# A change to a kernel

A Trainium2 kernel in Tile for eight cores. Each change is traced through the code before it is run; then its result is given, and at the end why.

## The inputs

From the reference program:

~~~python
D_MODEL = 1024
BATCH = 1
SEQ = 2048
DEPTH = 2
N_MIXERS = 3
BLOCK = 128
NORM_EPS = 1e-6
SB_HEADS = 16
SB_HEAD_DIM = 64
SB_WIDTH = SB_HEADS * SB_HEAD_DIM
MLA_HEADS = 8
MLA_NOPE_DIM = 128
MLA_ROPE_DIM = 64
MLA_QK_DIM = MLA_NOPE_DIM + MLA_ROPE_DIM
MLA_V_DIM = 128
MLA_Q_RANK = 256
MLA_KV_RANK = 128
MLA_WIDTH = MLA_HEADS * MLA_V_DIM
ROPE_THETA = 10000.0
SWA_HEADS = 16
SWA_KV_HEADS = 4
SWA_GROUP = SWA_HEADS // SWA_KV_HEADS
SWA_HEAD_DIM = 64
SWA_WINDOW = 128
SWA_WIDTH = SWA_HEADS * SWA_HEAD_DIM
kernel_name = 'hybrid_sb_mla_swa_gated_trunk'
_drawn_inputs = setup_float32
def setup_float32(seed: int = 0) -> dict:
    key = jax.random.key(0)
    ks = jax.random.split(key, 24)
    sb_in = 4 * SB_WIDTH
    mla_in = MLA_Q_RANK + MLA_KV_RANK + MLA_ROPE_DIM + MLA_WIDTH
    swa_in = SWA_WIDTH + 2 * SWA_KV_HEADS * SWA_HEAD_DIM + SWA_WIDTH
    return {
        'x': jax.random.normal(ks[0], (BATCH, SEQ, D_MODEL), jnp.float32),
        'l0_norm': _gain(ks[1], D_MODEL),
        'l0_w_in': _dense(ks[2], D_MODEL, sb_in),
        'l0_w_out': _dense(ks[3], SB_WIDTH, D_MODEL),
        'l1_norm': _gain(ks[4], D_MODEL),
        'l1_w_in': _dense(ks[5], D_MODEL, mla_in),
        'l1_q_a_norm': _gain(ks[6], MLA_Q_RANK),
        'l1_w_uq': _dense(ks[7], MLA_Q_RANK, MLA_HEADS * MLA_QK_DIM),
        'l1_kv_a_norm': _gain(ks[8], MLA_KV_RANK),
        'l1_w_ukv': _dense(ks[9], MLA_KV_RANK, MLA_HEADS * (MLA_NOPE_DIM + MLA_V_DIM)),
        'l1_q_head_norm': _gain(ks[10], MLA_QK_DIM),
        'l1_k_head_norm': _gain(ks[11], MLA_QK_DIM),
        'l1_w_out': _dense(ks[12], MLA_WIDTH, D_MODEL),
        'l2_norm': _gain(ks[13], D_MODEL),
        'l2_w_in': _dense(ks[14], D_MODEL, swa_in),
        'l2_q_head_norm': _gain(ks[15], SWA_HEAD_DIM),
        'l2_k_head_norm': _gain(ks[16], SWA_HEAD_DIM),
        'l2_sinks': 0.5 * jax.random.normal(ks[17], (SWA_HEADS,), jnp.float32),
        'l2_w_out': _dense(ks[18], SWA_WIDTH, D_MODEL),
        'l3_norm': _gain(ks[19], D_MODEL),
        'l3_w_in': _dense(ks[20], D_MODEL, sb_in),
        'l3_w_out': _dense(ks[21], SB_WIDTH, D_MODEL),
    }
def setup_float32(seed=0):
    import zlib
    import numpy as np
    out = dict(_drawn_inputs(seed))
    spreads = {}
    factors = {'l0_norm': 4.636,
     'l1_norm': 8.0,
     'l1_q_a_norm': 8.0,
     'l1_kv_a_norm': 8.0,
     'l1_q_head_norm': 8.0,
     'l1_k_head_norm': 8.0}
    for name, (base, spread) in spreads.items():
        noise = np.random.default_rng([zlib.crc32(name.encode()), seed]).standard_normal(out[name].shape)
        drawn = base * np.exp(spread * noise) if base else spread * noise
        out[name] = __import__('jax').numpy.asarray(drawn.astype(out[name].dtype))
    for name, factor in factors.items():
        out[name] = (out[name] * factor).astype(out[name].dtype)
    return out
def setup_inputs():
    return {k: jnp.asarray(v).astype(jnp.bfloat16) for k, v in setup_float32(0).items()}
~~~

## The kernel

This version passes the check below. Parts that the changes do not touch are left out, as marked.

~~~python
import math
import numpy as np
import ml_dtypes
import concourse.bass as bass
from concourse import mybir
AF = mybir.ActivationFunctionType
OP = mybir.AluOpType
AX = mybir.AxisListType
BF = mybir.dt.bfloat16
F16 = mybir.dt.float16
F32 = mybir.dt.float32
I32 = mybir.dt.int32
GROUPS = [list(range(8))]
S = 2048
D = 1024
# ... lines 16 to 22 left out
class _Off:
    def __init__(self, t, lo):
        self.t, self.lo = t, lo
    def __getitem__(self, idx):
        a, b, c = idx
        return self.t[a, b, c.start - self.lo:c.stop - self.lo]
def _consts():
    ident = np.eye(128, dtype=np.float32)
# ... lines 31 to 33 left out
    ones = np.ones((128, 128), np.float32)
    sel = np.zeros((128, 128), np.float32)
    sel[:64] = 1.0
    fold = np.tile(np.eye(64, dtype=np.float32), (2, 2))
    c = np.concatenate([ident, tri, neg8, ones, sel, fold], axis=1)
    half = 32
    inv = (10000.0 ** (-np.arange(half, dtype=np.float32) / half)).astype(np.float32)
    ang = inv[:, None] * np.arange(S, dtype=np.float32)[None, :]
    cos, sin = np.cos(ang), np.sin(ang)
    cs = np.concatenate([cos, cos, -sin, sin], axis=0).astype(np.float32)
    causal = np.where(i[None, :] <= i[:, None], 0.0, -1.0e9).astype(np.float32)
    dif = np.eye(128, dtype=np.float32) - np.eye(128, k=-1, dtype=np.float32)
# ... lines 46 to 60 stand in the diff
    out = outs[0]
# ... lines 62 to 67 stand in the diff
         tc.sbuf_pool(name="act", bufs=1) as act, \
         tc.sbuf_pool(name="wk", bufs=2) as wk, \
# ... lines 70 to 91 stand in the diff
                in_=ins["l0_w_in"][:, bass.ds(pid * 128 + j * 1024, 128)].rearrange("(k p) f -> p k f", p=128))
        identf = cst.tile([128, 128], F32, name="identf")
        c64 = cst.tile([128, 1], F16, name="c64")
        nc.vector.memset(c64[:], 0.5)
        onesf = cst.tile([128, 128], F32, name="onesf")
        nc.gpsimd.memset(onesf[:], 1.0)
        def rstd(dst, ssq, dim, shape, extra=1.0):
            xs = wk.tile(shape, F32, name=f"nx{len(cnt)}", tag=f"nx{shape[1]}", bufs=1)
            t = wk.tile(shape, F32, name=f"nt{len(cnt)}", tag=f"nt{shape[1]}", bufs=1)
            cnt.append(0)
            nc.vector.tensor_scalar(xs[:], ssq, 1.0 / dim, EPS, OP.mult, OP.add)
            nc.vector.tensor_scalar(dst.bitcast(I32), xs[:].bitcast(I32), -0.5, 1597463007.0, OP.mult, OP.add)
            for it in range(2):
                nc.vector.scalar_tensor_tensor(t[:], dst, -0.5, dst, OP.mult, OP.mult)
# ... lines 106 to 111 stand in the diff
        for a in range(2):
            junk = lp.tile([128, D], BF, name=f"junk{a}", tag="L")
            nc.scalar.activation(junk[:], xn[a][:], AF.Square, accum_out=s0[:, a:a + 1])
# ... lines 115 to 129 stand in the diff
        sg = act.tile([128, S], F16, name="sg")
        v = act.tile([128, 16, 128], F16, name="v")
        dv = act.tile([128, 20, 128], F16, name="dv")
# ... lines 133 to 146 stand in the diff
            for n, (j, dst) in enumerate(((0, qT), (1, kT), (3, sg))):
                pp = pm.tile([128, 512], F32, name=f"pj{c}{j}", tag="mm")
                for k in range(8):
                    nc.tensor.matmul(pp[:], w0[:, k, j * 128:(j + 1) * 128], xT[:, :, k, :], start=(k == 0), stop=(k == 7))
                    if k == 3:
                        yield
                nc.vector.tensor_copy(dst[:, cs], pp[:])
                yield
            pv = pm.tile([128, 4, 128], F32, name=f"pv{c}", tag="mm")
            for t in range(4):
                for k in range(8):
                    for e in range(2):
                        nc.tensor.matmul(pv[e * 64:(e + 1) * 64, t, :], xT[:, t * 2 + e, k, :], w0[:, k, 256:384],
                                         start=(k == 0), stop=(k == 7), skip_group_check=True)
                if t == 1:
                    yield
            nc.vector.tensor_copy(v[:, c * 4:c * 4 + 4, :], pv[:])
            yield
            if c == 0:
                nc.gpsimd.memset(v0n[:], 0.0)
                nc.vector.tensor_scalar(v0n[0:1, :], v[0:1, 0, :], -1.0, None, OP.mult)
                pb = pm.tile([128, 128], F32, name="pb", tag="mm")
                nc.tensor.matmul(pb[:], ones, v0n[:], start=True, stop=True)
                nc.vector.tensor_copy(v0b[:], pb[:])
            lo = 4 * c - 1 if c else 0
            for part in range(2 if c else 1):
                if part:
                    pd = pm.tile([128, 128], F32, name=f"pd{c}1", tag="mm")
                    blocks = [4 * c - 1]
                else:
                    pd = pm.tile([128, 4, 128], F32, name=f"pd{c}0", tag="mm")
                    blocks = range(4 * c, 4 * c + 4)
                for b in blocks:
                    dst = pd[:] if part else pd[:, b - 4 * c, :]
                    end = b == 4 * c + 3
                    nc.tensor.matmul(dst, dif, v[:, b, :], start=True, stop=end)
                    if not end:
                        nc.tensor.matmul(dst, nxt, v[:, b + 1, :], start=False, stop=True)
                if part:
                    nc.vector.tensor_copy(dv[:, c * 5 - 1, :], pd[:])
                else:
                    nc.vector.tensor_copy(dv[:, c * 5:c * 5 + 4, :], pd[:])
# ... lines 189 to 194 stand in the diff
                lt = L[c, j]
                for tb in range(max(0, j - 4 * c), 4):
                    for h in range(2):
                        nc.tensor.matmul(C[:, j, tb, h:h + 1], lt[:, h, tb * 128:(tb + 1) * 128], ones[:, 0:1], start=True, stop=True)
            for j in range(4 * c + 3, -1, -1):
                lo = max(0, j - 4 * c) * 128
                ts = slice(c * 512 + lo, (c + 1) * 512)
                z = pz.tile([128, 2, 512], F32, name=f"za{c}_{j}", tag="z")
                for h in range(2):
# ... lines 204 to 210 stand in the diff
                if j >= 4 * c:
                    blk = lt[:, :, lo:lo + 128]
                    nc.gpsimd.affine_select(out=blk, in_=blk, pattern=[[0, 2], [1, 128]], compare_op=OP.is_gt, fill=0.0,
                                            base=0, channel_multiplier=-1)
                L[c, j] = lt
                if j + 2 <= 4 * c + 3:
                    colsum(j + 2)
# ... lines 218 to 224 stand in the diff
                nc.vector.tensor_tensor(cum[:, j + 1, lo:4, :], cum[:, j + 2, lo:4, :], C[:, j + 1, lo:4, :], OP.add)
# ... lines 226 to 240 stand in the diff
                o = po.tile([128, 4, 2, 64], F32, name=f"o{c}_{j}", tag="o")
                jc, ji = j // 4, j % 4
                slot = jc * 5 + (3 if i == 3 else 4 if ji == 3 else ji)
                for tb in range(lo, 4):
                    for h in range(2):
                        nc.tensor.matmul(o[:, tb, h, :], at[:, h, tb * 128:(tb + 1) * 128], dv[:, slot, h * 64:(h + 1) * 64],
                                         start=True, stop=True)
# ... lines 248 to 255 stand in the diff
                z = pz.tile([128, 2, 512], F32, name=f"zb{c}_{j}", tag="z")
                lt = L.pop((c, j))
                for h in range(2):
                    nc.tensor.matmul(z[:, h, lo:512], tri, lt[:, h, lo:512], start=True, stop=True)
                at = wk.tile([128, 2, 512], F16, name=f"at{c}_{j}", tag="at", bufs=3)
                nc.scalar.activation(at[:, :, lo:512], z[:, :, lo:512], AF.Exp)
                if i >= 0:
                    blk = at[:, :, lo:lo + 128]
                    nc.gpsimd.affine_select(out=blk, in_=blk, pattern=[[0, 2], [1, 128]], compare_op=OP.is_gt, fill=0.0,
                                            base=0, channel_multiplier=-1)
# ... lines 266 to 297 stand in the diff
        gqa = cst.tile([128, 2], BF, name="gqa")
        gkva = cst.tile([128, 1], BF, name="gkva")
        g1 = cst.tile([128, 8], BF, name="g1")
        gn = cst.tile([128, 1], F32, name="gn")
        K = {}
        def hold(dst, srct):
            nc.gpsimd.tensor_copy(dst, srct)
        def load_small():
            uq = ins["l1_w_uq"][:, :].rearrange("(k p) f -> p k f", p=128)
            nc.sync.dma_start(out=wq[:, :, 0:192], in_=uq)
            nc.sync.dma_start(out=wq[:, :, 192:224], in_=uq[:, :, 160:192])
# ... lines 309 to 328 left out
            nc.gpsimd.tensor_tensor(gn[:], K["gqn"][:], K["gkn"][:], OP.mult)
            for c in range(2):
                nc.gpsimd.tensor_scalar(csk[:, c, :], csk[:, c, :], K["gkr"][:, 0:1], None, OP.mult)
        def load_wo(dst, name):
            for q in range(4):
                nc.sync.dma_start(out=dst[:, 2 * q:2 * q + 2, :],
                                  in_=ins[name][256 * q:256 * q + 256, :].rearrange("(k p) f -> p k f", p=128))
        def load_w1():
            wi = ins["l1_w_in"][:, :].rearrange("(k p) f -> p k f", p=128)
            nc.sync.dma_start(out=w1[:, :, 0:448], in_=wi[:, :, 0:448])
            nc.sync.dma_start(out=w1[:, :, 448:480], in_=wi[:, :, 416:448])
# ... lines 340 to 357 stand in the diff
                pp = pm.tile([128, 4, 128], F32, name=f"op{C}{m2}", tag="mm")
                for m in range(4):
                    mm = m2 * 4 + m
                    nc.tensor.matmul(pp[:, m, :], xr[:, C, mm * 128:(mm + 1) * 128], ident, start=True, stop=False)
                    for k in range(8):
# ... lines 363 to 371 stand in the diff
            yield
            r1 = wk.tile([128, 128], F32, name=f"r1{C}", tag="r1", bufs=1)
            rstd(r1[:], ps[:], D, [128, 128])
            pay = wk.tile([128, 5, 128], F16, name=f"pay{C}", tag="pay", bufs=1)
            pl = pm.tile([128, 4, 128], F32, name=f"pl{C}", tag="mm")
            for m in range(4):
                for k in range(8):
# ... lines 379 to 388 stand in the diff
            nc.tensor.matmul(ps2[:, 1, :], ones, sq2[:, 2, :], start=True, stop=False)
            nc.tensor.matmul(ps2[:, 1, :], ones, sq2[:, 2, :], start=False, stop=True)
            nc.tensor.matmul(ps2[:, 2, :], sel, sq2[:, 3, :], start=True, stop=True)
            nc.vector.tensor_scalar(pay[:, 4, :], ps2[:, 2, :], 1.0 / 64, None, OP.mult)
            r2 = wk.tile([128, 256], F32, name=f"r2{C}", tag="r2", bufs=1)
            rstd(r2[:], ps2[:, 0:2, :].rearrange("p a b -> p (a b)"), 256, [128, 256])
            for m in range(2):
                nc.vector.scalar_tensor_tensor(pay[:, m, :], lat[:, m, :], gqa[:, m:m + 1], r2[:, 0:128], OP.mult, OP.mult)
            nc.vector.scalar_tensor_tensor(pay[:, 2, :], lat[:, 2, :], gkva[:, 0:1], r2[:, 128:256], OP.mult, OP.mult)
            kc = wk.tile([128, 128], F16, name=f"kc{C}", tag="kc", bufs=1)
            nc.vector.tensor_tensor(kc[:], lat[:, 3, :], csk[:, C, :], OP.mult)
            pk = pm.tile([128, 128], F32, name=f"pk{C}", tag="mm")
            nc.tensor.matmul(pk[:], fold, kc[:], start=True, stop=True)
# ... lines 402 to 418 stand in the diff
            gt = G[C]
# ... lines 420 to 438 stand in the diff
                s1 = wk.tile([128, 512], BF, name=f"s1{c}", tag="th")
                nc.scalar.activation(s1[:], pn[:], AF.Square)
                nc.vector.tensor_scalar(qn[:, cs], pn[:], gn[:, 0:1], None, OP.mult)
                pr = pm.tile([128, 512], F32, name=f"pr{c}", tag="mm")
                for k in range(2):
                    nc.tensor.matmul(pr[:], wq[:, k, 128:256], lat(k), start=(k == 0), stop=(k == 1))
                s2 = wk.tile([128, 512], BF, name=f"s2{c}", tag="sl")
                nc.scalar.activation(s2[:], pr[:], AF.Square)
                nc.vector.scalar_tensor_tensor(qr[:, cs], pr[:], K["gqr"][:, 0:1], csq[:], OP.mult, OP.mult)
                yield
                ps = pm.tile([128, 4], F32, name=f"psq{c}", tag="mm")
# ... lines 450 to 455 left out
                pk = pm.tile([128, 512], F32, name=f"pkn{c}", tag="mm")
                nc.tensor.matmul(pk[:], wkv[:, 0:128], lat(2), start=True, stop=True)
                s3 = wk.tile([128, 512], BF, name=f"s3{c}", tag="th")
                nc.scalar.activation(s3[:], pk[:], AF.Square)
                kt = wk.tile([128, 512], F32, name=f"kt{c}", tag="tmp", bufs=3)
                nc.vector.tensor_copy(kt[:], pk[:])
                ps2 = pm.tile([128, 4], F32, name=f"psk{c}", tag="mm")
# ... lines 463 to 468 left out
                prk = pm.tile([128, 512], F32, name=f"prk{c}", tag="mm")
                for t in range(4):
                    dgk = wk.tile([128, 128], F32, name=f"dgk{c}{t}", tag="dgk")
                    nc.vector.tensor_scalar(dgk[:], identf[:], rkc[:, t:t + 1], None, OP.mult)
                    nc.tensor.matmul(prk[:, t * 128:(t + 1) * 128], onesf[:], dgk[:], start=True, stop=True)
                nc.vector.tensor_tensor(kn[:, cs], kt[:], prk[:], OP.mult)
                nc.vector.tensor_tensor(kr[:, cs].rearrange("p (a b) -> p a b", a=4), lat(3),
                                        prk[:].rearrange("p (a b) -> p a b", a=4), OP.mult)
                yield
                pv = pm.tile([128, 4, 128], F32, name=f"pvm{c}", tag="mm")
                for t in range(4):
# ... lines 480 to 590 stand in the diff
~~~

## The check

Each version is built for the chip and then run in the instruction-level simulator with its race detector on. The run must end, and the outputs must be finite and agree with the reference within bounds. A version can fail by a data race, a semaphore race, a deadlock, NaN or inf, wrong values, a read of memory that it has not written, or a refusal by the build. The simulator fills memory that was never written with NaN and refuses most reads of bytes that still belong to an earlier tile. Tile gives a tile its slot at its first write; tiles of one tag take their slots in the order in which the code first writes them, while other ready work may be reordered; a deadlock over slots is found when the kernel is built. The race detector takes semaphore waits and drains, with what follows from them, as order. Queue order serves between TensorE's matmuls and transposes, except in the row-tile case below; on another engine it does not order a compute instruction's write after an earlier compute instruction's read, whatever the distance. It also counts as data races, when nothing orders them, two engines on one PSUM bank and 32-partition quadrant, reads included; two matmuls from different row tiles of one tiling mode into one bank and quadrant; and two Pool instructions in which different Q7 cores both read or both write the same 16 partitions, the cores being counted from each operand's start partition. A wait on an engine's compute instruction covers its earlier compute instructions. Most reads of SBUF or PSUM bytes last written under another tensor's name are refused, padding included.

## Change 1, to the kernel above

~~~diff
--- before.py
+++ after.py
@@ -46,15 +46,23 @@
     nxt = np.zeros((128, 128), np.float32)
     nxt[0, 127] = -1.0
     return np.concatenate([c, causal, dif, nxt], axis=1).astype(ml_dtypes.bfloat16), cs
-def _mix(main, filler, n):
-    for _ in main:
-        for _ in range(n):
-            if next(filler, StopIteration) is StopIteration:
-                break
-def _run(*gens):
-    for g in gens:
-        for _ in g:
-            pass
+class _Fill:
+    def __init__(self):
+        self.gens = []
+    def add(self, *gens):
+        self.gens.extend(gens)
+    def step(self, n=1):
+        while n and self.gens:
+            try:
+                next(self.gens[0])
+                n -= 1
+            except StopIteration:
+                self.gens.pop(0)
+    def drain(self):
+        self.step(10 ** 9)
+def _space(n):
+    for _ in range(n):
+        yield
 def kernel(tc, ins, outs):
     nc = tc.nc
     x = ins["x"]
@@ -62,6 +70,7 @@
     c_np, cs_np = _consts()
     c_dram = nc.inline_tensor(c_np)
     cs_dram = nc.inline_tensor(cs_np)
+    csh_dram = nc.inline_tensor(cs_np.astype(np.float16))
     pid = nc.sync.partition_id()
     with tc.sbuf_pool(name="cst", bufs=1) as cst, \
          tc.sbuf_pool(name="wp", bufs=1) as wp, \
@@ -70,22 +79,26 @@
          tc.sbuf_pool(name="lp", bufs=13) as lp, \
          tc.psum_pool(name="pz", bufs=2) as pz, \
          tc.psum_pool(name="pm", bufs=2) as pm, \
-         tc.psum_pool(name="po", bufs=2) as po:
+         tc.psum_pool(name="po", bufs=2) as po, \
+         tc.manual_schedule():
+        warm = cst.tile([128, 2], F32, name="warm")
+        nc.vector.memset(warm[:], 0.0)
+        nc.scalar.activation(warm[:, 0:1], warm[:, 1:2], AF.Softplus)
         xn = []
         for a in range(2):
             t = lp.tile([128, D], BF, name=f"xn{a}", tag="L")
             for b in range(2):
                 nc.sync.dma_start(out=t[b * 64:(b + 1) * 64, :], in_=x[0, bass.ds(pid * 64 + (2 * a + b) * 512, 64), :])
             xn.append(t)
-        gbc = wk.tile([128, D], BF, name="gbc", tag="lat", bufs=1)
-        nc.gpsimd.dma_start(gbc[:], ins["l0_norm"][:].partition_broadcast(128))
+        g0 = cst.tile([128, 8], BF, name="g0")
+        nc.sync.dma_start(g0[:], ins["l0_norm"][:].rearrange("(k p) -> p k", p=128))
         cb = cst.tile([128, 9 * 128], BF, name="cb")
         nc.sync.dma_start(cb[:], c_dram[:, :])
         ident, tri, ones, sel, fold = (cb[:, 0:128], cb[:, 128:256], cb[:, 384:512], cb[:, 512:640], cb[:, 640:768])
         causal = cb[:, 768:896]
         dif = cb[:, 896:1024]
         nxt = cb[:, 1024:1152]
-        w0 = wp.tile([128, 8, 512], BF, name="w0")
+        w0 = wp.tile([128, 8, 512], BF, name="w0", tag="w0")
         for j in (0, 1, 3, 2):
             nc.sync.dma_start(
                 out=w0[:, :, j * 128:(j + 1) * 128],
@@ -106,6 +119,14 @@
                 nc.vector.tensor_tensor(t[:], t[:], xs[:], OP.mult)
                 nc.vector.scalar_tensor_tensor(dst, t[:], 1.5, dst, OP.add, OP.mult)
         cnt = []
+        x01 = wp.tile([128, 2, 8, 8, 64], F16, name="x01", tag="x01")
+        x23 = wp.tile([128, 2, 8, 8, 64], F16, name="x23", tag="x23")
+        xc = [x01[:, 0], x01[:, 1], x23[:, 0], x23[:, 1]]
+        def gather_x(c):
+            with tc.collective(replica_groups=GROUPS, shared_outs=[xc[c]], sems=1) as cc:
+                (r,) = cc.sems
+                inc = cc.remote_dma_broadcast_einops(xc[c], xh[:, :, c * 64:(c + 1) * 64], remote_sem=r, repeat="R p k t -> S p R k t")
+                cc.wait_inc(r, inc, acquire=[xc[c]])
         xh = wk.tile([128, 8, 256], F16, name="xh", tag="sq1", bufs=1)
         s0 = wk.tile([128, 2], F32, name="s0", tag="s0", bufs=1)
         r0 = wk.tile([128, 2], F32, name="r0", tag="r0", bufs=1)
@@ -115,15 +136,16 @@
         for a in range(2):
             rstd(r0[:, a:a + 1], s0[:, a:a + 1], D, [128, 1])
             t = lp.tile([128, D], F16, name=f"xs{a}", tag="L")
-            nc.vector.scalar_tensor_tensor(t[:], xn[a][:], r0[:, a:a + 1], gbc[:], OP.mult, OP.mult)
+            nc.vector.tensor_scalar(t[:], xn[a][:], r0[:, a:a + 1], None, OP.mult)
             for q in range(2):
                 pp = pm.tile([128, 4, 128], F32, name=f"xt{a}{q}", tag="mm")
                 for k in range(4):
                     kk = q * 4 + k
                     nc.tensor.matmul(pp[:, k, :], t[:, kk * 128:(kk + 1) * 128], ident, start=True, stop=True)
-                eng = nc.scalar.copy if q else nc.vector.tensor_copy
-                eng(xh[:, q * 4:q * 4 + 4, a * 128:(a + 1) * 128], pp[:])
-        x1 = act.tile([128, 2, 8, 128], F16, name="x1")
+                qs = slice(q * 4, q * 4 + 4)
+                nc.vector.tensor_tensor(xh[:, qs, a * 128:(a + 1) * 128], pp[:], g0[:, qs].unsqueeze(2).to_broadcast([128, 4, 128]), OP.mult)
+            gather_x(2 * a)
+            gather_x(2 * a + 1)
         x1g = wk.tile([128, 8, 128], F16, name="x1g", bufs=1)
         qT = act.tile([128, S], F16, name="qT")
         kT = act.tile([128, S], F16, name="kT")
@@ -133,14 +155,6 @@
         v0n = act.tile([128, 128], F16, name="v0n")
         v0b = act.tile([128, 128], F32, name="v0b")
         og = act.tile([128, S], F16, name="og")
-        xc = {}
-        def gather_x(c):
-            dst = wp.tile([128, 8, 8, 64], F16, name=f"xc{c}", tag="xc", bufs=2)
-            with tc.collective(replica_groups=GROUPS, shared_outs=[dst[:]], sems=1) as cc:
-                (r,) = cc.sems
-                inc = cc.remote_dma_broadcast_einops(dst[:], xh[:, :, c * 64:(c + 1) * 64], remote_sem=r, repeat="R p k t -> S p R k t")
-                cc.wait_inc(r, inc, acquire=[dst[:]])
-            xc[c] = dst
         def proj0(c):
             cs = slice(c * 512, (c + 1) * 512)
             xT = xc[c]
@@ -189,6 +203,9 @@
             yield
         L = {}
         W = {}
+        A = {}
+        TH = {}
+        OA = {}
         def phase_a(c):
             C = po.tile([128, 16, 4, 2], F32, name=f"C{c}", tag="o")
             def colsum(j):
@@ -204,7 +221,7 @@
                     hp = slice(h * 64, h * 64 + 64)
                     nc.tensor.matmul(z[:, h, lo:512], kT[hp, j * 128:(j + 1) * 128], qT[hp, ts], start=True, stop=True)
                 if lo:
-                    lt = _Off(lp.tile([128, 2, 512 - lo], F16, name=f"L{c}_{j}", tag=f"L{lo}", bufs=1), lo)
+                    lt = _Off(lp.tile([128, 2, 512 - lo], F16, name=f"L{c}_{j}", tag=f"L{lo}", bufs=2), lo)
                 else:
                     lt = lp.tile([128, 2, 512], F16, name=f"L{c}_{j}", tag="L")
                 nc.scalar.activation(lt[:, :, lo:512], z[:, :, lo:512], AF.Softplus, scale=0.125)
@@ -218,7 +235,7 @@
                 yield
             colsum(1)
             colsum(0)
-            cum = wk.tile([128, 17, 4, 2], F32, name=f"cum{c}", tag="cum", bufs=1)
+            cum = wk.tile([128, 17, 4, 2], F32, name=f"cum{c}", tag="cum", bufs=2)
             nc.gpsimd.memset(cum[:, 0:4 * c + 5], 0.0)
             for j in range(4 * c + 2, -2, -1):
                 lo = max(0, j + 1 - 4 * c)
@@ -226,15 +243,16 @@
             W[c] = cum
             yield
         def phase_b(c):
-            cs = slice(c * 512, (c + 1) * 512)
-            w = wk.tile([128, 17, 4, 2], F32, name=f"w{c}", tag="w", bufs=1)
-            acc = wk.tile([128, 4, 2, 64], F32, name=f"acc{c}", tag="acc", bufs=1)
+            w = wk.tile([128, 17, 4, 2], F32, name=f"w{c}", tag="w", bufs=2)
+            acc = [wk.tile([128, 4, 2, 64], F32, name=f"acc{c}{e}", tag=f"acc{e}", bufs=1) for e in range(2)]
+            A[c] = acc
             pend = []
             def setup():
+                nc.gpsimd.memset(acc[1][:], 0.0)
                 nc.scalar.activation(w[:, 0:4 * c + 5], W[c][:, 0:4 * c + 5], AF.Exp, scale=-1.0)
-                nc.vector.tensor_tensor(acc[:], v0b[:].rearrange("p (h d) -> p h d", h=2).unsqueeze(1).to_broadcast([128, 4, 2, 64]),
+                nc.vector.tensor_tensor(acc[0][:], v0b[:].rearrange("p (h d) -> p h d", h=2).unsqueeze(1).to_broadcast([128, 4, 2, 64]),
                                         w[:, 0].unsqueeze(3).to_broadcast([128, 4, 2, 64]), OP.mult)
-                nc.vector.tensor_tensor(acc[:], acc[:], v[:, 4 * c:4 * c + 4, :].rearrange("p t (h d) -> p t h d", h=2), OP.add)
+                nc.vector.tensor_tensor(acc[0][:], acc[0][:], v[:, 4 * c:4 * c + 4, :].rearrange("p t (h d) -> p t h d", h=2), OP.add)
             def av(j, at):
                 i = j - 4 * c
                 lo = max(0, i)
@@ -248,8 +266,8 @@
                 tmp = wk.tile([128, 4, 2, 64], F32, name=f"tm{c}_{j}", tag="tmp", bufs=3)
                 nc.vector.tensor_tensor(tmp[:, lo:4], o[:, lo:4], w[:, j + 1, lo:4, :].unsqueeze(3).to_broadcast([128, 4 - lo, 2, 64]),
                                         OP.mult)
-                eng = nc.vector if j % 3 == 2 else nc.gpsimd
-                eng.tensor_tensor(acc[:, lo:4], acc[:, lo:4], tmp[:, lo:4], OP.add)
+                e = 0 if j % 3 == 2 or j == 0 else 1
+                (nc.vector, nc.gpsimd)[e].tensor_tensor(acc[e][:, lo:4], acc[e][:, lo:4], tmp[:, lo:4], OP.add)
             for j in range(4 * c + 3, -1, -1):
                 i = j - 4 * c
                 lo = max(0, i) * 128
@@ -266,32 +284,44 @@
                 if j == 4 * c + 3:
                     setup()
                 pend.append((j, at))
-                if len(pend) > 1:
+                if len(pend) > 2:
                     av(*pend.pop(0))
                 yield
             av(*pend.pop(0))
             th = wk.tile([128, 512], F16, name=f"th{c}", tag="th")
-            nc.scalar.activation(th[:], sg[:, cs], AF.Tanh, scale=0.5)
+            nc.scalar.activation(th[:], sg[:, c * 512:(c + 1) * 512], AF.Tanh, scale=0.5)
+            TH[c] = th
+            yield
+            av(*pend.pop(0))
+        def finish_b(c):
+            cs = slice(c * 512, (c + 1) * 512)
+            acc = A[c]
             sl = wk.tile([128, 512], F16, name=f"sl{c}", tag="sl")
-            nc.vector.scalar_tensor_tensor(sl[:], th[:], 1.0, sg[:, cs], OP.add, OP.mult)
-            ah = wk.tile([128, 4, 128], F16, name=f"ah{c}", tag="ah", bufs=1)
-            nc.vector.tensor_copy(ah[:], acc[:].rearrange("p t h d -> p t (h d)"))
-            ot = po.tile([128, 4, 128], F32, name=f"ot{c}", tag="o")
+            nc.vector.scalar_tensor_tensor(sl[:], TH[c][:], 1.0, sg[:, cs], OP.add, OP.mult)
+            yield
+            ah = wk.tile([128, 4, 128], F16, name=f"ah{c}", tag="ah", bufs=2)
+            nc.vector.tensor_tensor(ah[:], acc[0][:].rearrange("p t h d -> p t (h d)"), acc[1][:].rearrange("p t h d -> p t (h d)"), OP.add)
+            yield
+            ot = pm.tile([128, 4, 128], F32, name=f"ot{c}", tag="mm")
             for t in range(4):
                 nc.tensor.matmul(ot[:, t, :], ah[:, t, :], ident, start=True, stop=True)
             nc.vector.scalar_tensor_tensor(og[:, cs], ot[:].rearrange("p t f -> p (t f)"), 0.5, sl[:], OP.mult, OP.mult)
-            yield
-        def exchange(name, src, dt=F16, rearrange=None, repeat=None, shape=None, bufs=1):
-            dst = wp.tile(shape, dt, name=name, tag="xc", bufs=2) if name[:2] in ("ya", "la") else \
-                act.tile(shape, dt, name=name, tag="x" + {"ob": "oa"}.get(name[:2], name[:2]), bufs=bufs)
-            with tc.collective(replica_groups=GROUPS, shared_outs=[dst[:]], sems=1) as cc:
+            if c % 2:
+                C = c // 2
+                OA[C] = exchange(f"oa{C}", og[:, C * 1024:(C + 1) * 1024].rearrange("p (s f) -> p s f", s=8),
+                                 rearrange="R p S f -> S p R f", shape=[128, 8, 128])
+            yield
+        def exchange(name, src, dt=F16, rearrange=None, repeat=None, shape=None, dst=None, tag=None, bufs=1):
+            if dst is None:
+                dst = wp.tile(shape, dt, name=name, tag=tag or "x" + name[:2], bufs=bufs)[:]
+            with tc.collective(replica_groups=GROUPS, shared_outs=[dst], sems=1) as cc:
                 (r,) = cc.sems
-                inc = cc.remote_dma_broadcast_einops(dst[:], src, remote_sem=r, rearrange=rearrange, repeat=repeat)
-                cc.wait_inc(r, inc, acquire=[dst[:]])
+                inc = cc.remote_dma_broadcast_einops(dst, src, remote_sem=r, rearrange=rearrange, repeat=repeat)
+                cc.wait_inc(r, inc, acquire=[dst])
             return dst
         wq = wp.tile([128, 2, 256], BF, name="wq")
         wkv = wp.tile([128, 256], BF, name="wkv")
-        w1 = wp.tile([128, 8, 1536], BF, name="w1")
+        w1 = wp.tile([128, 8, 1536], BF, name="w1", tag="w1")
         xr = act.tile([128, 2, D], BF, name="xr")
         wo0 = wp.tile([128, 8, D], BF, name="wo0", tag="wo")
         csk = cst.tile([128, 2, 128], F32, name="csk")
@@ -340,18 +370,19 @@
             nc.sync.dma_start(out=w1[:, :, 480:512], in_=wi[:, :, 384:416])
             for q in range(4):
                 nc.sync.dma_start(out=w1[:, :, 512 + 256 * q:768 + 256 * q], in_=wi[:, :, 448 + 256 * q:704 + 256 * q])
-        qn = act.tile([128, S], F16, name="qn")
-        qr = act.tile([128, S], F16, name="qr")
-        kn = act.tile([128, S], F16, name="kn")
-        kr = act.tile([128, S], F16, name="kr")
-        vm = act.tile([128, 16, 128], F16, name="vm")
         gm = og
         X = {}
         G = {}
+        def late_tiles():
+            nonlocal x1, vm, qn, qr, kn, kr
+            t = wp.tile([128, 4096], F16, name="late", tag="w0")
+            x1 = t[:, 0:2048].rearrange("p (c m t) -> p c m t", c=2, m=8)
+            vm = t[:, 2048:4096].rearrange("p (b f) -> p b f", b=16)
+            t = wp.tile([128, 4, 2048], F16, name="qk", tag="x23")
+            qn, qr, kn, kr = (t[:, i] for i in range(4))
+        x1 = vm = qn = qr = kn = kr = None
         def mla_in(C):
-            oa = exchange(f"oa{C}", og[:, C * 1024:(C + 1) * 1024].rearrange("p (s f) -> p s f", s=8),
-                          rearrange="R p S f -> S p R f", shape=[128, 8, 128])
-            yield
+            oa = OA[C]
             sq = wk.tile([128, 8, 128], BF, name=f"sq1{C}", tag="sq1", bufs=1)
             for m2 in range(2):
                 ms = slice(m2 * 4, m2 * 4 + 4)
@@ -363,9 +394,12 @@
                         nc.tensor.matmul(pp[:, m, :], wo0[:, k, mm * 128:(mm + 1) * 128], oa[:, k, :], start=False, stop=(k == 7))
                     if m % 2:
                         yield
-                nc.vector.tensor_copy(x1[:, C, ms, :], pp[:])
-                nc.gpsimd.tensor_tensor(x1g[:, ms], x1[:, C, ms], g1[:, ms].unsqueeze(2).to_broadcast([128, 4, 128]), OP.mult)
-                nc.vector.tensor_tensor(sq[:, ms], x1[:, C, ms], x1[:, C, ms], OP.mult)
+                (nc.scalar.copy if C else nc.vector.tensor_copy)(x1[:, C, ms, :], pp[:])
+                nc.vector.tensor_tensor(x1g[:, ms], pp[:], g1[:, ms].unsqueeze(2).to_broadcast([128, 4, 128]), OP.mult)
+                if C:
+                    nc.scalar.activation(sq[:, ms], pp[:], AF.Square)
+                else:
+                    nc.gpsimd.tensor_tensor(sq[:, ms], x1[:, C, ms], x1[:, C, ms], OP.mult)
             ps = pm.tile([128, 128], F32, name=f"ssq1{C}", tag="mm")
             for k in range(8):
                 nc.tensor.matmul(ps[:], ones, sq[:, k, :], start=(k == 0), stop=(k == 7))
@@ -379,10 +413,22 @@
                     nc.tensor.matmul(pl[:, m, :], w1[:, k, m * 128:(m + 1) * 128], x1g[:, k, :], start=(k == 0), stop=(k == 7))
                 if m % 2:
                     yield
+            gt = wk.tile([128, 8, 128], F16, name=f"gt{C}", tag="sq1", bufs=1)
+            def gates(m2):
+                pg = pm.tile([128, 4, 128], F32, name=f"pg{C}{m2}", tag="mm")
+                for m in range(4):
+                    mm = m2 * 4 + m
+                    for k in range(8):
+                        nc.tensor.matmul(pg[:, m, :], w1[:, k, 512 + mm * 128:512 + (mm + 1) * 128], x1g[:, k, :],
+                                         start=(k == 0), stop=(k == 7))
+                    if m % 2:
+                        yield
+                nc.vector.tensor_tensor(gt[:, m2 * 4:m2 * 4 + 4, :], pg[:], r1[:].unsqueeze(1).to_broadcast([128, 4, 128]), OP.mult)
             lat = wk.tile([128, 4, 128], F32, name=f"lat{C}", tag="lat", bufs=1)
             nc.vector.tensor_tensor(lat[:], pl[:], r1[:].unsqueeze(1).to_broadcast([128, 4, 128]), OP.mult)
             sq2 = wk.tile([128, 4, 128], BF, name=f"sq2{C}", tag="sq2", bufs=1)
             nc.vector.tensor_tensor(sq2[:], lat[:], lat[:], OP.mult)
+            yield from gates(0)
             ps2 = pm.tile([128, 3, 128], F32, name=f"ssq2{C}", tag="mm")
             nc.tensor.matmul(ps2[:, 0, :], ones, sq2[:, 0, :], start=True, stop=False)
             nc.tensor.matmul(ps2[:, 0, :], ones, sq2[:, 1, :], start=False, stop=True)
@@ -402,17 +448,7 @@
             nc.vector.tensor_copy(pay[:, 3, :], pk[:])
             X[C] = exchange(f"la{C}", pay[:], repeat="R p f t -> S p R f t", shape=[128, 8, 5, 128])
             yield
-            gt = wk.tile([128, 8, 128], F16, name=f"gt{C}", tag="sq1", bufs=1)
-            for m2 in range(2):
-                pg = pm.tile([128, 4, 128], F32, name=f"pg{C}{m2}", tag="mm")
-                for m in range(4):
-                    mm = m2 * 4 + m
-                    for k in range(8):
-                        nc.tensor.matmul(pg[:, m, :], w1[:, k, 512 + mm * 128:512 + (mm + 1) * 128], x1g[:, k, :],
-                                         start=(k == 0), stop=(k == 7))
-                    if m % 2:
-                        yield
-                nc.vector.tensor_tensor(gt[:, m2 * 4:m2 * 4 + 4, :], pg[:], r1[:].unsqueeze(1).to_broadcast([128, 4, 128]), OP.mult)
+            yield from gates(1)
             G[C] = gt
             yield
         def mla_gate(C):
@@ -420,19 +456,23 @@
             tt = wk.tile([128, 8, 128], F16, name=f"tt{C}", tag="lat", bufs=1)
             nc.scalar.activation(tt[:], gt[:], AF.Tanh, scale=0.5)
             nc.vector.scalar_tensor_tensor(gt[:], tt[:], 1.0, gt[:], OP.add, OP.mult)
-            G[C] = exchange(f"ga{C}", gt[:], rearrange="R p S f -> S p R f", shape=[128, 8, 128])
+            G[C] = exchange(f"ga{C}", gt[:], rearrange="R p S f -> S p R f", shape=[128, 8, 128], bufs=2)
         sc = 1.0 / math.sqrt(192.0)
         rqc = act.tile([128, 16], F32, name="rqc")
         def mla_up(C):
             la = X[C]
+            cq = []
+            for n in range(2):
+                t = wk.tile([128, 512], F16, name=f"csq{C}{n}", tag="csq", bufs=2)
+                nc.sync.dma_start(t[:], csh_dram[:, (2 * C + n) * 512:(2 * C + n + 1) * 512])
+                cq.append(t)
             for n in range(2):
                 rs = slice(n * 4, n * 4 + 4)
                 c = C * 2 + n
                 cs = slice(c * 512, (c + 1) * 512)
                 def lat(f):
                     return la[:, rs, f, :]
-                csq = wk.tile([128, 512], F32, name=f"csq{c}", tag="csq", bufs=1)
-                nc.sync.dma_start(csq[:], cs_dram[:, cs])
+                csq = cq[n]
                 pn = pm.tile([128, 512], F32, name=f"pn{c}", tag="mm")
                 for k in range(2):
                     nc.tensor.matmul(pn[:], wq[:, k, 0:128], lat(k), start=(k == 0), stop=(k == 1))
@@ -480,111 +520,159 @@
                     nc.tensor.matmul(pv[:, t, :], la[:, n * 4 + t, 2, :], wkv[:, 128:256], start=True, stop=True)
                 nc.vector.tensor_copy(vm[:, c * 4:c * 4 + 4, :], pv[:])
                 yield
-        def mla_attn(tb):
-            ga = G[tb // 8]
+        P = {}
+        def attn_s(tb, u):
             n = (tb + 1) * 128
             ts = slice(tb * 128, (tb + 1) * 128)
-            nt = (n + 1023) // 1024
-            zs = []
-            mx = wk.tile([128, 2], F32, name=f"mx{tb}", tag="mx")
-            for u in range(nt):
-                w = min(1024, n - u * 1024)
+            w = min(1024, n - u * 1024)
+            if u == 0:
+                P[tb] = (wk.tile([128, 2], F32, name=f"nm{tb}", tag="nm", bufs=3), wk.tile([128, 2], F32, name=f"sm{tb}", tag="sm", bufs=3), [])
+            nm, sm, p = P[tb]
+            if n <= 512:
+                z = pm.tile([128, 512], F32, name=f"s{tb}_{u}", tag="mm")
+            else:
                 z = pz.tile([128, 1024], F32, name=f"s{tb}_{u}", tag="z")
-                for b in range(0, w, 512):
-                    e = min(512, w - b)
-                    ks = slice(u * 1024 + b, u * 1024 + b + e)
-                    last = u * 1024 + b + e == n
-                    nc.tensor.matmul(z[:, b:b + e], qn[:, ts], kn[:, ks], start=True, stop=False)
-                    nc.tensor.matmul(z[:, b:b + e], qr[:, ts], kr[:, ks], start=False, stop=not last)
-                    if last:
-                        nc.tensor.matmul(z[:, b + e - 128:b + e], ident, causal, start=False, stop=True)
-                nc.vector.reduce_max(mx[:, u:u + 1], z[:, 0:w], axis=AX.X)
-                zs.append((z, w))
-            nm = wk.tile([128, 1], F32, name=f"nm{tb}", tag="nm")
+            for b in range(0, w, 512):
+                e = min(512, w - b)
+                ks = slice(u * 1024 + b, u * 1024 + b + e)
+                last = u * 1024 + b + e == n
+                nc.tensor.matmul(z[:, b:b + e], qn[:, ts], kn[:, ks], start=True, stop=False)
+                nc.tensor.matmul(z[:, b:b + e], qr[:, ts], kr[:, ks], start=False, stop=not last)
+                if last:
+                    nc.tensor.matmul(z[:, b + e - 128:b + e], ident, causal, start=False, stop=True)
+            mx = wk.tile([128, 1], F32, name=f"mx{tb}{u}", tag="mx")
+            nc.vector.reduce_max(mx[:], z[:, 0:w], axis=AX.X)
+            nc.vector.tensor_scalar(nm[:, u:u + 1], mx[:], rqc[:, tb:tb + 1], -1.0, OP.mult, OP.mult)
+            pu = lp.tile([128, 1024], F16, name=f"p{tb}_{u}", tag="L")
+            p.append(pu)
+            nc.scalar.activation(pu[:, 0:w], z[:, 0:w], AF.Exp, bias=nm[:, u:u + 1], scale=rqc[:, tb:tb + 1],
+                                 accum_out=sm[:, u:u + 1])
+        def attn_n(tb):
+            nm, sm, p = P[tb]
+            nt = len(p)
+            rs = wk.tile([128, 2], F32, name=f"rs{tb}", tag="rs")
+            dg = [wk.tile([128, 128], F16, name=f"dg{tb}{u}", tag="dg", bufs=4) for u in range(nt)]
             if nt == 2:
-                nc.vector.tensor_tensor(mx[:, 0:1], mx[:, 0:1], mx[:, 1:2], OP.max)
-            nc.vector.tensor_scalar(nm[:], mx[:, 0:1], rqc[:, tb:tb + 1], -1.0, OP.mult, OP.mult)
-            p = [lp.tile([128, 1024], F16, name=f"p{tb}_{u}", tag="L") for u in range(nt)]
-            sm = wk.tile([128, 2], F32, name=f"sm{tb}", tag="sm")
-            for u, (z, w) in enumerate(zs):
-                nc.scalar.activation(p[u][:, 0:w], z[:, 0:w], AF.Exp, bias=nm[:, 0:1], scale=rqc[:, tb:tb + 1],
-                                     accum_out=sm[:, u:u + 1])
-            rs = wk.tile([128, 1], F32, name=f"rs{tb}", tag="rs")
-            if nt == 2:
-                nc.vector.tensor_tensor(rs[:], sm[:, 0:1], sm[:, 1:2], OP.add)
-                nc.vector.reciprocal(rs[:], rs[:])
+                nt_ = wk.tile([128, 1], F32, name=f"nn{tb}", tag="nn")
+                f = wk.tile([128, 2], F32, name=f"f{tb}", tag="f")
+                nc.vector.tensor_tensor(nt_[:], nm[:, 0:1], nm[:, 1:2], OP.min)
+                nc.scalar.activation(f[:], nm[:], AF.Exp, bias=nt_[:, 0:1], scale=-1.0)
+                nc.vector.tensor_tensor(sm[:], sm[:], f[:], OP.mult)
+                nc.vector.tensor_tensor(rs[:, 0:1], sm[:, 0:1], sm[:, 1:2], OP.add)
+                nc.vector.reciprocal(rs[:, 0:1], rs[:, 0:1])
+                for u in range(2):
+                    nc.vector.tensor_scalar(dg[u][:], ident, f[:, u:u + 1], rs[:, 0:1], OP.mult, OP.mult)
             else:
-                nc.vector.reciprocal(rs[:], sm[:, 0:1])
-            dg = wk.tile([128, 128], F16, name=f"dg{tb}", tag="dg")
-            nc.vector.tensor_scalar(dg[:], ident, rs[:, 0:1], None, OP.mult)
+                nc.vector.reciprocal(rs[:, 0:1], sm[:, 0:1])
+                nc.vector.tensor_scalar(dg[0][:], ident, rs[:, 0:1], None, OP.mult)
+            P[tb] = (p, dg)
+        def attn_av(tb):
+            p, dg = P.pop(tb)
+            nt = len(p)
+            ga = G[tb // 8]
+            ts = slice(tb * 128, (tb + 1) * 128)
             pt = [lp.tile([128, 8, 128], F16, name=f"pt{tb}_{u}", tag="L") for u in range(nt)]
             nb = tb + 1
+            o = po.tile([128, 128], F32, name=f"om{tb}", tag="o")
+            def av(b0):
+                for b in range(b0, min(nb, b0 + 4)):
+                    nc.tensor.matmul(o[:], vm[:, b, :], pt[b // 8][:, b % 8, :], start=(b == 0), stop=(b == nb - 1))
             for b0 in range(0, nb, 4):
                 b1 = min(nb, b0 + 4)
                 pp = pm.tile([128, 4, 128], F32, name=f"tp{tb}_{b0}", tag="mm")
                 for b in range(b0, b1):
-                    nc.tensor.matmul(pp[:, b - b0, :], p[b // 8][:, (b % 8) * 128:(b % 8 + 1) * 128], dg[:], start=True, stop=True)
-                eng = nc.scalar.copy if (b0 // 4) % 2 else nc.vector.tensor_copy
+                    nc.tensor.matmul(pp[:, b - b0, :], p[b // 8][:, (b % 8) * 128:(b % 8 + 1) * 128], dg[b // 8][:], start=True, stop=True)
+                eng = nc.vector.tensor_copy if (b0 // 4) % 3 == 0 else nc.scalar.copy
                 eng(pt[b0 // 8][:, b0 % 8:b0 % 8 + b1 - b0, :], pp[:, 0:b1 - b0, :])
-            o = po.tile([128, 128], F32, name=f"om{tb}", tag="o")
-            for b in range(nb):
-                nc.tensor.matmul(o[:], vm[:, b, :], pt[b // 8][:, b % 8, :], start=(b == 0), stop=(b == nb - 1))
+                if b0:
+                    av(b0 - 4)
+                if b0 % 8 == 4:
+                    yield
+            av((nb - 1) // 4 * 4)
             nc.vector.scalar_tensor_tensor(gm[:, ts], o[:], 0.5, ga[:, tb % 8, :], OP.mult, OP.mult)
+            yield
+        def attn(tbs):
+            prev = None
+            for tb in tbs:
+                for u in range(tb // 8 + 1):
+                    attn_s(tb, u)
+                    yield
+                if prev is not None:
+                    yield from attn_av(prev)
+                attn_n(tb)
+                prev = tb
+            yield from attn_av(prev)
         def mla_out(C):
             oa = exchange(f"ob{C}", gm[:, C * 1024:(C + 1) * 1024].rearrange("p (s f) -> p s f", s=8),
-                          rearrange="R p S f -> S p R f", shape=[128, 8, 128])
+                          rearrange="R p S f -> S p R f", shape=[128, 8, 128], tag="xoa")
+            yield
+            yb = wp.tile([128, 2, 8, 512], BF, name=f"yb{C}", tag=("wo", "w1")[C])
             for n in range(2):
                 pp = pm.tile([128, 512], F32, name=f"fo{C}{n}", tag="mm")
+                for m in range(4):
+                    nc.tensor.matmul(pp[:, m * 128:(m + 1) * 128], x1[:, C, n * 4 + m, :], ident, start=(m == 0), stop=False)
                 for k in range(8):
-                    nc.tensor.matmul(pp[:], oa[:, k, :], wo1[:, k, n * 512:(n + 1) * 512], start=(k == 0), stop=False)
-                for m in range(4):
-                    nc.tensor.matmul(pp[:, m * 128:(m + 1) * 128], x1[:, C, n * 4 + m, :], ident, start=False, stop=(m == 3))
-                y = wk.tile([128, 512], BF, name=f"y{C}{n}", tag="y", bufs=1)
+                    nc.tensor.matmul(pp[:], oa[:, k, :], wo1[:, k, n * 512:(n + 1) * 512], start=False, stop=(k == 7))
+                    if k == 3:
+                        yield
+                y = wk.tile([128, 512], BF, name=f"y{C}{n}", tag="ah", bufs=2)
                 nc.vector.tensor_copy(y[:], pp[:])
-                ya = exchange(f"ya{C}{n}", y[:], dt=BF, repeat="R p f -> S p R f", shape=[128, 8, 512], bufs=2)
+                ya = exchange(f"ya{C}{n}", y[:], dt=BF, repeat="R p f -> S p R f", dst=yb[:, n])
                 nc.sync.dma_start(out=out[0, C * 1024:(C + 1) * 1024, n * 512:(n + 1) * 512].rearrange("(r p) f -> p r f", p=128),
-                                  in_=ya[:])
+                                  in_=ya)
+                yield
         id_dram = nc.inline_tensor(np.eye(128, dtype=np.float32))
-        gather_x(0)
-        gather_x(1)
-        _run(proj0(0))
-        gather_x(2)
-        f = proj0(1)
-        _mix(phase_a(0), f, 2)
-        _run(f)
-        hold(wq[0:1, 0, 0:1], qT[0:1, 512:513])
-        hold(xr[0:1, :, 0:1], qT[0:1, 512:514].unsqueeze(2))
+        F = _Fill()
+        def main(gen, n):
+            for _ in gen:
+                F.step(n)
+        F.add(proj0(0))
+        F.drain()
+        hold(wq[0:1, 0, 0:1], x23[0:1, 1, 0, 0, 0:1])
+        hold(xr[0:1, :, 0:1], x23[0:1, 1, 0, 0, 0:2].unsqueeze(2))
         load_small()
-        gather_x(3)
-        _run(phase_b(0))
-        hold(wo0[0:1, :, 0:1], kT[0:1, 512:520].unsqueeze(2))
+        hold(wo0[0:1, :, 0:1], x23[0:1, 1, 0, 0, 0:8].unsqueeze(2))
         load_wo(wo0, "l0_w_out")
-        f = proj0(2)
-        _mix(phase_a(1), f, 2)
-        _run(f)
-        hold(w1[0:1, 0, 0:1536:256], kT[0:1, 512:518])
+        hold(w1[0:1, 0, 0:1536:256], x23[0:1, 1, 0, 0, 0:6])
         load_w1()
-        _run(phase_b(1))
-        f = proj0(3)
-        m0 = mla_in(0)
-        next(m0)
-        _mix(phase_a(2), f, 1)
-        _run(f)
-        _run(phase_b(2))
-        _mix(phase_a(3), m0, 1)
-        _run(m0)
+        F.add(proj0(1))
+        main(phase_a(0), 2)
+        F.drain()
+        wo1 = wp.tile([128, 8, D], BF, name="wo1", tag="x01")
+        load_wo(wo1, "l1_w_out")
+        F.add(proj0(2))
+        main(phase_a(1), 1)
+        F.drain()
+        main(phase_b(0), 0)
+        F.add(finish_b(0), proj0(3))
+        F.step(2)
+        main(phase_b(1), 1)
+        F.drain()
+        late_tiles()
+        F.add(finish_b(1), _space(5))
+        main(phase_a(2), 1)
+        F.drain()
+        F.add(mla_in(0))
+        main(phase_b(2), 1)
+        F.drain()
         mla_gate(0)
-        f = mla_up(0)
-        _mix(phase_b(3), f, 1)
-        _run(f)
-        _run(mla_in(1))
+        F.add(finish_b(2), _space(3), mla_up(0))
+        main(phase_a(3), 1)
+        F.drain()
+        F.add(_space(7), attn(range(4)))
+        main(phase_b(3), 1)
+        F.drain()
+        F.add(finish_b(3))
+        F.drain()
+        F.add(attn(range(4, 8)))
+        F.step(6)
+        m1 = mla_in(1)
+        main(m1, 0)
         mla_gate(1)
-        wo1 = wp.tile([128, 8, D], BF, name="wo1", tag="wo")
-        load_wo(wo1, "l1_w_out")
-        for tb in range(8):
-            mla_attn(tb)
-        _run(mla_up(1))
-        mla_out(0)
-        for tb in range(8, 16):
-            mla_attn(tb)
-        mla_out(1)
+        F.drain()
+        F.add(mla_out(0))
+        main(mla_up(1), 1)
+        F.add(attn(range(8, 16)))
+        F.drain()
+        F.add(mla_out(1))
+        F.drain()
~~~

### Trace

1. Hunks in order.
- `_mix`/`_run` become `_Fill` and `_space`.
- `csh_dram` is added, `tc.manual_schedule()` is entered, `warm` is added, and `g0` replaces `gbc`.
- `w0` gets a tag. `x01`/`x23` (wp) replace the `xc` tiles, with four gathers inside the prologue loop. The norm gain moves to the PSUM evacuation.
- `L{lo}`, `cum` and `w` get two buffers. `acc` splits in two. `av` lags by two. `finish_b` is split off, with `ot` moved to pm and `oa` exchanged there.
- `exchange` takes `dst`/`tag`. `late_tiles` reuses tags w0 and x23. `mla_in` reads `OA` and splits its gates. `csq` becomes F16.
- Attention is cut into `attn_s`/`attn_n`/`attn_av`. `mla_out` puts the residual first and uses `yb` in tags wo/w1. The driver is new.

2. Prologue. For a=0, `xh[:, qs, 0:128]` is written for both q, then gathers 0 and 1 send columns 0:64 and 64:128. For a=1, columns 128:256 follow. Every slice sent is complete. `pp[:]` is PSUM F32, `g0` is SBUF BF broadcast over tokens, and the out is SBUF F16. That is one PSUM input on VectorE, which is legal. g0[p,k] is gain k*128+p, matching transposed row p of block kk. `warm` is memset before its ACT read.

3. `xc[c]` is a slice such as `x01[:, 0]`, shape [128,8,8,64]. `xT[:, :, k, :]` gives 8*64 = 512 columns, and `xT[:, t*2+e, k, :]` gives 64. Both index as before.

4. Is anything read before it is written through `hold`? `x23[0:1, 1, 0, 0, 0:8]` lies in gather 3's destination, emitted earlier with `acquire=[xc[c]]`. `w1[0:1, 0, 0:1536:256]` has 6 elements against `0:6`; the wo0 and xr forms are [1,8,1] and [1,2,1]. All start at partition 0, so one Q7 core does them. The DMA overwrite that follows is an ordinary tracked write after write.

5. Tag reuse in wp, by size and last reader.
- x01 is 2*8*8*64*2 = 16384 B and `wo1` 8*1024*2 = 16384. The load follows the `F.drain()` that ends proj0(1), the last reader.
- x23 and `qk` are 16384 each; w0 and `late` are 8192 each. `late_tiles()` follows the drain of proj0(3).
- `yb0` takes "wo" after mla_in(1), wo0's last reader. `yb1` (16384) takes "w1" (24576) after the same.
- `oa0`, `oa1`, `ob0`, `ob1` share xoa. oa0 is read in mla_in(0) before finish_b(3) sends oa1, and mla_in(1) precedes mla_out(0).
The views x1, vm, qn and so on belong to the new tiles, and each range is written by mla_in or mla_up before its reader, so no old name shows through.

6. Does lp run out of its 13 "L" slots? phase_a(0) and phase_a(1) together hold 1+5 = 6, with two slots per `L{lo}`, one per chunk. phase_a(2) needs 9 after phase_b(0) and phase_b(1) popped theirs. phase_a(3) needs 13, after phase_b(2). In phase_b(3) the fill is `_space(7)`: steps after j=15..9 are empty, and the eighth, after j=8, runs `attn_s(0, 0)`. By then j=12,11,10,9,8 have given back five slots through emitted tri matmuls. Later steps take about one slot while another j frees one. No wait points forward.

7. acc and TH. `acc1` has one buffer; the memset in phase_b(1)'s `setup` needs acc0's chunk-0 reads done. `F.step(2)` emits `sl` and the `ah` add first, so the readers precede the writer. finish_b(1) and finish_b(2) are drained in phase_a(2) and phase_a(3), before the next setup. `TH[2]` is consumed at the head of phase_a(3)'s fill, before mla_up reuses "th". The sum holds: j=0 and j%3==2 go to acc[0], which starts from v0b and v; the rest go to zeroed acc[1]; `ah` adds them. Pend: after the loop two entries remain and two `av` calls take them.

8. PSUM slots: 4+2+2 banks. phase_a holds C in po while its fills use only pm. For phase_b(3), `attn_s` with n<=512 uses pm, leaving pz alone, and tb<4 has no yield inside av, so `om` is not held. `F.step(6)` stops inside `attn_av(5)` holding one po bank; mla_in(1) uses only pm. The tight place is `main(mla_up(1), 1)` over mla_out(0): `pp` stays in one pm slot across the k==3 yield. mla_up then has one slot: pn is read out before pr is written, pk before psk, and prk is emptied before its yield. One slot suffices if slots come from what is free, as described for the scheduler. Lines 450-455 and 463-468 are left out and could only matter by holding a second bank.

9. `mla_out`: `start=(m == 0)` writes 128 columns, and m=1..3 are start=False in other columns. The Trainium skill's PSUM page says a first matmul clears the bits of the whole 2 KiB bank on its quadrants, so m=1 overwrites and sets. The eight k matmuls then add on set bits. The values are right, and only one group is open.

10. Attention. nm_u = -m_u. `nt_` = min = -m. f_u = exp(-nm_u + nt_) = exp(m_u - m). sm*f summed is the denominator and dg[u] = f_u/sum, so both halves agree. At tb=8, u=1 has w=128, with causal on it. At tb=7, nt=1 with w=1024. av at nb=5: av(0) at b0=4, then av(4); start at b=0, stop at 4. Live nm: two of three; dg: at most four.

11. mla_in: for C=1, ACT and DVE both read `pp`; Tile serialises same-bank pairs within a tensor. Gates take "sq1" only after the ssq matmuls read sq. r1 lives to gates(1), and nothing rewrites it between. gm overwrites og: attn 0..7 writes columns below 1024, sent by oa0; 8..15 follow oa1.

12. Space in bytes per partition.
- wp: 8192+16384+16384+24576+16384+1024+512+2048+10240+4096 = 99840.
- act: 30528. lp: 26624+6144 = 32768.
- wk: sq1 4096, tmp 6144, at 6144, acc 4096, th/sl/ah 6144, norms about 3200, cum/w 2176, the rest about 12800: near 44800.
- cst: near 4736.
The sum is about 212672 against about 208 KiB usable (the SBUF page). It fits by what is printed, but only by a few hundred bytes at most, and lines 309-328 may add small tiles. This stays open as the chief risk.

13. Sync queue: the wo1 load waits on PE reads emitted earlier, and csq loads come later. Every core runs one program order, so collectives meet in the same order.

14. Weighing: no race or wrong value was found. The riskiest new access is the reuse of x23 as `qk`, closed by the `F.drain()` before `late_tiles()`. Remaining doubts are the narrow SBUF total and the pm slot shared by mla_up(1) and mla_out(0). The forecast is a pass.

Verdict before the run: it passes the check (chance of passing: 70 in 100).

### Result

The version passed the check.

## Why change 1 passed

A near version deadlocked:

~~~text
concourse.bass_interp.DeadlockException: Deadlock detected!
Tile csq10_2915 (needed by I-2916, InstDMACopy from kernel.py::467) is waiting for a slot of tag 'csq' of pool 'wk' (bufs=2); all of that tag's slots are held by csq00_1819, csq01_1821.
Tile acc11_855 (needed by I-862, InstMemset from kernel.py::251) is waiting for a slot of tag 'acc1' of pool 'wk' (bufs=1); all of that tag's slots are held by acc01_786.
Tile acc10_854 (needed by I-864, InstTensorTensor from kernel.py::253) is waiting for a slot of tag 'acc0' of pool 'wk' (bufs=1); all of that tag's slots are held by acc00_785.
[cut]
~~~

From that version to this one:

~~~diff
--- before.py
+++ after.py
@@ -646,4 +646,5 @@
         main(phase_b(0), 0)
         F.add(finish_b(0), proj0(3))
+        F.step(2)
         main(phase_b(1), 1)
         F.drain()
@@ -659,5 +660,5 @@
         main(phase_a(3), 1)
         F.drain()
-        F.add(attn(range(4)))
+        F.add(_space(7), attn(range(4)))
         main(phase_b(3), 1)
         F.drain()
~~~

The break shown is in `acc`, whose tags `acc0` and `acc1` have `bufs=1`. Chunk 0's last readers are the `ah` add in `finish_b(0)`. Chunk 1's first writers are in `setup`, run in the first trip of `phase_b(1)`: `nc.gpsimd.memset(acc[1][:], 0.0)` and the VectorE multiply into `acc[0]`. `main` advances `phase_b(1)` before it steps the filler. `F.step(2)` therefore emits `sl` and the `ah` add first.

Without it the near version wrote `setup` ahead of `ah`. Its message names this pair: `acc11_855` waits on `acc01_786` and `acc10_854` on `acc00_785`. The VectorE write into `acc10` stands before the `ah` add that would free `acc00`, so neither moves. The rule that follows: under `tc.manual_schedule()` and one tag, a tile's first write must not be written ahead of the read that alone frees its slot when that read stands behind it in the same engine's order. The `csq10` line is likely downstream.

`_space(7)` guards the 13 slots of lp's tag `"L"`, all held after `phase_a(3)` (j=0..12). It delays `attn_s(0, 0)` until j=12..8 have given back five. The printed message names no `"L"` tile; no run of that hunk alone is shown.

On a chip. No chip run of this version is shown, and a pass in the simulator leaves that open.

The trace in hindsight. Step 7 decided it: `F.step(2)` puts "`sl` and the `ah` add first, so the readers precede the writer". Step 6 closed the 13-slot tag with the right count of seven empty steps and five freed slots.

Two false steps. Step 7 says that the memset needs "acc0's chunk-0 reads done"; the memset writes `acc[1]`, so it waits for chunk 0's reads under tag `acc1`. The `ah` add reads both halves, so the conclusion stands. The other is in step 10, "Live nm: two of three". After `attn_n`, `P[tb]` keeps only `(p, dg)`, and it runs before the next `attn_s`, so in code order one is live.

Step 14 ranked x23 as riskiest; the near run broke on `acc` instead. Step 12's sum and step 8's pm slots leaned on left-out lines, and step 8 also on an assumption about how slots are handed out. The pass settles that space suffices and that the build finds no slot cycle.

To carry over. When a tail that reads a single-buffered tile is moved into a filler interleaved with the next phase, check that the tail's last read is emitted before that phase's first write to the same tag. Count the slots held at the filler's first step too.
